# A change to a kernel

A Trainium2 kernel in raw Bass. Each change is traced through the code before it is run; then its result is given, and at the end why.

## The inputs

From the reference program:

~~~python
D_MODEL = 2048
BATCH = 1
SEQ = 256
DEPTH = 1
DEC_BATCH = 8
DEC_SEQ = 16
PAST_LEN = 128
CHUNK = 64
HEAD_DIM = 128
FOX_HEADS = 8
FOX_WIDTH = FOX_HEADS * HEAD_DIM
GDN_HEADS = 8
GDN_DK = 128
GDN_DV = 128
GDN_QK_WIDTH = GDN_HEADS * GDN_DK
GDN_V_WIDTH = GDN_HEADS * GDN_DV
GDN_CONV_CH = 2 * GDN_QK_WIDTH + GDN_V_WIDTH
CONV_W = 4
MIX_WIDTH = FOX_WIDTH + GDN_V_WIDTH
IN_SPLITS = (FOX_WIDTH, FOX_WIDTH, FOX_WIDTH, FOX_HEADS,
             GDN_QK_WIDTH, GDN_QK_WIDTH, GDN_V_WIDTH, GDN_HEADS, GDN_HEADS, GDN_V_WIDTH)
IN_COLS = sum(IN_SPLITS)
QBLK = 128
D_FF = ((8 * D_MODEL + 3 * 256 - 1) // (3 * 256)) * 256
DEEPNORM_ALPHA = (2 * DEPTH) ** 0.25
DEEPNORM_BETA = (8 * DEPTH) ** -0.25
FGATE_BIAS_MEAN = 2.0
DT_MIN = 0.001
DT_MAX = 0.1
LN_EPS = 1e-5
RMS_EPS = 1e-6
L2_EPS = 1e-6
kernel_name = 'hybrid_fox_gdn_streaming_encoder_step'
~~~

The reference program's inputs, by name, type and shape:

~~~text
x_prompt: float32 [1, 256, 2048]
x_sample: float32 [8, 16, 2048]
cache_fox_k: float32 [1, 8, 128, 8, 128]
cache_fox_v: float32 [1, 8, 128, 8, 128]
cache_fox_logf: float32 [1, 8, 128, 8]
state_gdn: float32 [1, 8, 8, 128, 128]
state_gdn_conv: float32 [1, 8, 3, 3072]
ln_in_g: float32 [2048]
ln_in_b: float32 [2048]
w_in: float32 [1, 2048, 7192]
fox_f_bias: float32 [1, 8]
fox_norm_w: float32 [1, 128]
gdn_conv_w: float32 [1, 4, 3072]
gdn_a_log: float32 [1, 8]
gdn_dt_bias: float32 [1, 8]
gdn_norm_w: float32 [1, 128]
w_out: float32 [1, 2048, 2048]
ln_mix_g: float32 [1, 2048]
ln_mix_b: float32 [1, 2048]
ffn_w_gate: float32 [1, 2048, 5632]
ffn_w_up: float32 [1, 2048, 5632]
ffn_w_down: float32 [1, 5632, 2048]
ln_ffn_g: float32 [1, 2048]
ln_ffn_b: float32 [1, 2048]
~~~

## The kernel

This version passes the check below. Parts that the changes do not touch are left out, as marked.

~~~python
from contextlib import ExitStack
import numpy as np
import concourse.bass as bass
from concourse import mybir
F32 = mybir.dt.float32
F32R = mybir.dt.float32r
I32 = mybir.dt.int32
ALU = mybir.AluOpType
ACT = mybir.ActivationFunctionType
AX = mybir.AxisListType.X
P = 128
D = 2048
TT = 3
TOK = TT * P
HEADS = 8
HD = 128
NB = 8
NQ = 16
DFF = 5632
KD = D // P
CW = 512
# ... lines 22 to 27 left out
TAP = 4
# ... lines 29 to 47 left out
G_END = G_DN1 + NCB * NP_DN[1]
C_ID, C_ONE, C_LP, C_LS, C_UP, C_US = (P * n for n in range(6))
C_MP = 6 * P
# ... lines 51 to 56 stand in the diff
STORE_AT = 12
HIDDEN_AT = (4, 7, 10)
GDN_LEVEL = 23
C_BM = C_LV + LEVELS * P
NC = C_BM + NB
def constants():
    i = np.arange(P)
    row, col = i[:, None], i[None, :]
    same = row // NQ == col // NQ
# ... lines 66 to 71 left out
    c[:, C_US:C_US + P] = (row > col) & same
    c[:, C_MP + P:C_MP + 2 * P] = np.where(col <= row, 0, NEG)
# ... lines 74 to 80 stand in the diff
    def __init__(self, program):
        self.program, self.at = program, next(program)
# ... lines 83 to 85 left out
def encoder_layer(nc, x_prompt, x_sample, cache_k, cache_v, cache_logf, state_gdn, state_conv, ln_in_g, ln_in_b,
# ... lines 87 to 92 left out
    def sem(name):
        if name not in sems:
# ... lines 95 to 101 stand in the diff
    def gate_event(step):
        return sem(next(name for name, steps in GATE_STEPS.items() if step in steps))
    def gate_count(step):
        return next(steps.index(step) + 1 for steps in GATE_STEPS.values() if step in steps)
# ... lines 106 to 108 left out
    def sb(ctx, name, shape, dt=F32):
        return ctx.enter_context(nc.sbuf_tensor(name, shape, dt))
    with top:
# ... lines 112 to 118 left out
        cn = sb(top, "cn", [P, NC])
        bank = [top.enter_context(nc.psum_tensor(f"bank{n}", [P, 512], F32)) for n in range(8)]
        halves = raw[:].rearrange("p a c -> p (a c)")
        gb_last = (halves[:, 0:D], halves[:, D:2 * D])
        ident, ones = cn[:, C_ID:C_ID + P], cn[:, C_ONE:C_ONE + P]
# ... lines 124 to 138 left out
        def plain_parts(w, row, c0, slot, dmas=1):
            part = CW // dmas
# ... lines 141 to 253 left out
        def x_evac_act(act, r, norm):
            act.wait_ge(sem("x_ps"), ROUNDS * norm + r + 1)
            dst, src = x_evac(r, aT_hi)
            nc.scalar.activation(dst, src, ACT.Copy).then_inc(sem("x_high"), 1)
        def x_evac_dve(dve, r, norm):
            dve.wait_ge(sem("x_high"), ROUNDS * norm + r + 1)
            lo, src = x_evac(r, aT_lo)
            nc.vector.tensor_tensor(lo, src, x_evac(r, aT_hi)[0], ALU.subtract).then_inc(sem("x_low"), 1)
# ... lines 262 to 278 left out
        mid = ExitStack()
        with mid:
# ... lines 281 to 283 left out
            work_b = sb(mid, "work_b", [P, 2 * NB * HD])
            gb = (work_a[:, 0:D], work_b[:, 0:D])
# ... lines 286 to 292 stand in the diff
            eL = sb(mid, "eL", [P, 2 + NB, HEADS])
            beta = sb(mid, "beta", [P, TT, HEADS])
# ... lines 295 to 300 stand in the diff
            with ExitStack() as ctx:
                wg = sb(ctx, "wg", [P, KD, 24])
# ... lines 303 to 316 left out
                cwraw = sb(ctx, "cwraw", [TAP * 24, P])
# ... lines 318 to 320 left out
                def gates_pe(pe):
# ... lines 322 to 327 left out
                    last.then_inc(gate_event("st_ps"), 1)
                    pe.wait_ge(gate_event("wg_low"), gate_count("wg_low"))
# ... lines 330 to 334 left out
                    last.then_inc(gate_event("g_ps"), 1)
                    yield 20
                    pe.wait_ge(gate_event("gT"), gate_count("gT"))
                    for t in range(TT):
                        last = nc.tensor.transpose(bank[4][:, t * 24:t * 24 + 24], gT[:, t * P:(t + 1) * P],
                                                   ident[0:24, 0:24])
# ... lines 341 to 346 stand in the diff
                        for j, (l, r) in enumerate(pairs):
                            ins = nc.tensor.matmul(sums_ps[:, col:col + r.free_size()], l, r,
# ... lines 349 to 356 left out
                    for t in range(2):
                        sums(S_TP + 8 * t, [(ones, gl[:, t, :])])
# ... lines 359 to 370 stand in the diff
                    nc.scalar.activation(wg_hi[:], wg[:], ACT.Copy).then_inc(gate_event("wg_high"), 1)
                    nc.scalar.activation(ea[:], alog[:], ACT.Exp).then_inc(gate_event("ea"), 1)
                    yield 17
                    act.wait_ge(gate_event("g_ps"), gate_count("g_ps"))
                    nc.scalar.activation(gT[:], bank[3][0:24, 0:TOK], ACT.Copy).then_inc(gate_event("gT"), 1)
                    yield 20
                    act.wait_ge(gate_event("mag"), gate_count("mag"))
                    nc.scalar.activation(mag[:], mag[:], ACT.Exp, scale=-1.0).then_inc(gate_event("emag"), 1)
                    act.wait_ge(gate_event("emag"), gate_count("emag"))
                    nc.scalar.activation(mag[:], mag[:], ACT.Ln, bias=1.0).then_inc(gate_event("lnmag"), 1)
                    nc.scalar.activation(beta[:], gate[:, :, 16:24], ACT.Tanh, scale=0.5).then_inc(gate_event("tanhb"), 1)
                    yield 30
                    act.wait_ge(gate_event("sums"), gate_count("sums"))
                    nc.scalar.activation(eG[:], sums_ps[:, S_G:S_G + 24].rearrange("p (t h) -> p t h", t=TT), ACT.Exp)
                    nc.scalar.activation(eR[:], sums_ps[:, S_R:S_R + 24].rearrange("p (t h) -> p t h", t=TT), ACT.Exp)
                    nc.scalar.activation(eL[:], sums_ps[:, S_TP:S_CC].rearrange("p (t h) -> p t h", h=HEADS), ACT.Exp)\
                        .then_inc(gate_event("exps"), 1)
                def gates_dve(dve):
                    yield 0
                    dve.wait_ge(gate_event("wg_high"), gate_count("wg_high"))
                    nc.vector.tensor_tensor(wg_lo[:], wg[:], wg_hi[:], ALU.subtract).then_inc(gate_event("wg_low"), 1)
                    dve.wait_ge(gate_event("st_ps"), gate_count("st_ps"))
                    for j in range(2):
# ... lines 394 to 399 stand in the diff
                    link(dve, nc.vector.tensor_tensor(
                        gate[:], bank[4][:, 0:72].rearrange("p (t c) -> p t c", t=TT), bias, ALU.add))
                    link(dve, nc.vector.tensor_scalar(gate[:, :, 0:8], gate[:, :, 0:8], -1.0, None, ALU.mult))
                    nc.vector.scalar_tensor_tensor(out=mag[:], in0=gate[:, :, 0:16], scalar=-1.0,
                                                   in1=gate[:, :, 0:16], op0=ALU.mult, op1=ALU.max)\
                        .then_inc(gate_event("mag"), 1)
                    yield 24
                    dve.wait_ge(gate_event("lnmag"), gate_count("lnmag"))
                    link(dve, nc.vector.scalar_tensor_tensor(out=soft[:], in0=gate[:, :, 0:16], scalar=0.0,
                                                             in1=mag[:], op0=ALU.max, op1=ALU.add))
                    nc.vector.tensor_scalar(lf[:], soft[:, :, 0:8], -1.0, None, ALU.mult).then_inc(gate_event("lf_ready"), 1)
                    dve.wait_ge(gate_event("ea"), gate_count("ea"))
# ... lines 412 to 414 left out
                    nc.vector.tensor_tensor(
                        glb[:], gl[:, 2, :].unsqueeze(1).broadcast_to([P, NB, HEADS]),
                        cn[:, C_BM:C_BM + NB].unsqueeze(2).broadcast_to([P, NB, HEADS]), ALU.mult)\
                        .then_inc(gate_event("gl_ready"), 1)
                    dve.wait_ge(gate_event("tanhb"), gate_count("tanhb"))
# ... lines 420 to 423 left out
                    dve.wait_ge(gate_event("exps"), gate_count("exps"))
# ... lines 425 to 431 left out
                    nc.vector.tensor_copy(ccache[:], sums_ps[:, S_CC:S_CC + 64].rearrange("p (b h) -> p b h", b=NB))
                    link(dve, nc.vector.tensor_reduce(tsum[:], tsel[:].rearrange("p b h -> p h b"), AX, ALU.add))
# ... lines 434 to 441 stand in the diff
                    load_gb(sp, gb, ln_in_g, ln_in_b)
                    sp.dma_start(x_res[:, 1, :], x_prompt[0, P:2 * P, :]).then_inc(sem("x_in1"), 16)
# ... lines 444 to 450 left out
                def start_pool(pool):
                    pool.dma_start(cn[:], const_in).then_inc(sem("consts"), 16)
# ... lines 453 to 472 left out
                    pool_wait(pool, gate_event("lf_ready"), gate_count("lf_ready"))
# ... lines 474 to 506 left out
                def start_pe(pe):
# ... lines 508 to 510 left out
                    gemm(pe, G_FOX, NP_IN, aT_hi, aT_lo, 0, 3 * HD, ACC, "acc", 0, first=True,
                         between=Course(gates_pe(pe)))
# ... lines 513 to 518 stand in the diff
                fbuf = sb(ctx, "fbuf", [P, TT, 3 * HD])
                kc, vc = (work_b[:, n * NB * HD:(n + 1) * NB * HD].rearrange("p (b c) -> p b c", b=NB) for n in (0, 1))
# ... lines 521 to 532 left out
                fo = sb(ctx, "fo", [P, TT, HD])
                fsq = sb(ctx, "fsq", [P, TT, HD])
# ... lines 535 to 546 stand in the diff
                    yield 2
                    pe.wait_ge(sem("f_buf"), TT * (h + 1))
# ... lines 549 to 588 left out
                    nc.tensor.transpose(b7[:, 0:P], sc[:, 2, 0:P], ident).then_inc(sem("f_pT_ps1"), 1)
# ... lines 590 to 601 left out
                    last.then_inc(sem("f_o_ps"), 1)
# ... lines 603 to 610 left out
                    def W(name):
                        act.wait_ge(sem(name), h + 1)
# ... lines 613 to 637 left out
                def fox_dve(dve, h):
                    def W(name):
                        dve.wait_ge(sem(name), h + 1)
                    own = [0]
                    def after(ins):
                        own[0] += 1
                        ins.then_inc(sem("f_own"), 1)
                        dve.wait_ge(sem("f_own"), F_OWN * h + own[0])
# ... lines 646 to 722 left out
                def fox_pool(pool):
# ... lines 724 to 726 left out
                    def store(h, last):
# ... lines 728 to 734 left out
                        if not last:
                            pool_wait(pool, sem("f_kcT_ps1"), h + 1)
                            load_cache(kc, cache_k, h + 1, "kc_in")
                            pool_wait(pool, sem("f_o_ps"), h + 1)
# ... lines 739 to 765 left out
            with ExitStack() as ctx:
                early = sb(ctx, "early", [P, 3 * SEG * (NQ + 3)])
                ext = early[:].rearrange("p (a s q) -> p a s q", a=3, s=SEG)
                A, B, T = (early[:, n * TOK:(n + 1) * TOK].rearrange("p (t c) -> p t c", t=TT) for n in range(3))
                cv = work_a[:, 0:3 * TOK].rearrange("p (a c) -> p a c", a=3)
                R, vn, oq = (cv[:, n, :].rearrange("p (t c) -> p t c", t=TT) for n in range(3))
                nq = work_a[:, 3 * TOK:].rearrange("p (a t c) -> p a t c", a=3, t=TT)
                ke = sb(ctx, "ke", [P, TT, HD])
                gT2 = sb(ctx, "g_kqT", [P, 2, TOK])
                dec = sb(ctx, "dec", [P, TT, P])
                go = dec
                U = sb(ctx, "U", [P, TT, P])
# ... lines 778 to 786 stand in the diff
                nrs = sb(ctx, "nrs", [P, 2, TT])
                npol = sb(ctx, "npol", [P, 2, TT])
                grs = sb(ctx, "grs", [P, TT])
                zg = gbuf[:, :, 0:HD]
                kTn, qTn = gT2[:, 0, :], gT2[:, 1, :]
                cvb = (b3, b4, b5)
                lv = [cn[:, C_LV + n * P:C_LV + (n + 1) * P] for n in range(LEVELS)]
                def n_tiles(level):
                    return TT if (1 << level) < NQ else 2
                def tl(x, t, c=P):
                    return x[:, t * c:(t + 1) * c]
                def gdn_pe(pe, h):
                    def W(name):
                        pe.wait_ge(sem(name), h + 1)
                    def L(name, n, per_head):
                        pe.wait_ge(sem(name), per_head * h + n)
                    yield 2
                    pe.wait_ge(sem("g_buf"), TT * (h + 1))
# ... lines 805 to 817 stand in the diff
                    yield 19
                    W("g_nq")
# ... lines 820 to 822 left out
                    W("g_nk")
                    for t in range(TT):
# ... lines 825 to 833 stand in the diff
                    for t in range(TT):
                        last = nc.tensor.matmul(tl(b7, t), tl(qTn, t), tl(kTn, t), start=True, stop=True)
# ... lines 836 to 908 stand in the diff
                        last = nc.tensor.transpose(tl(b6, t), go[:, t, :], ident)
                    last.then_inc(sem("g_oT_ps"), 1)
                def gdn_act(act, h):
                    def W(name):
                        act.wait_ge(sem(name), h + 1)
                    def L(name, n, per_head):
                        act.wait_ge(sem(name), per_head * h + n)
                    yield 2
                    for a in range(3):
                        yield 2 + a
                        L("g_raw_ps", a + 1, 3)
                        nc.scalar.activation(ext[:, a, :, 3:], cvb[a][:, 0:TOK].rearrange("p (s q) -> p s q", q=NQ),
                                             ACT.Copy).then_inc(sem("g_ext"), 1)
                        nc.scalar.activation(cv[:, a, :], cvb[a][:, 0:TOK], ACT.Copy,
                                             scale=cw[:, bass.ds((TAP - 1) * 24 + a * 8 + h, 1)])\
# ... lines 924 to 936 left out
                    for t in range(TT):
                        last = nc.scalar.activation(nq[:, 0, t, :], tl(b6, t), ACT.Copy, scale=nrs[:, 0, t:t + 1])
# ... lines 939 to 963 stand in the diff
                    W("g_S1_ps")
                    nc.scalar.activation(S1[:], b4[:, 0:P], ACT.Copy).then_inc(sem("g_S1"), 1)
                    yield 48
                    W("g_oT_ps")
                    nc.scalar.activation(mixT_hi[:, bass.ds(h + HEADS, 1), :], b6[:, 0:TOK].unsqueeze(1), ACT.Copy,
                                         scale=nwg2[:]).then_inc(sem("g_mix_hi"), 1)
                def gdn_dve(dve, h):
                    V = nc.vector
                    def W(name):
                        dve.wait_ge(sem(name), h + 1)
                    def L(name, n, per_head):
                        dve.wait_ge(sem(name), per_head * h + n)
                    own = [0]
                    def after(ins):
                        own[0] += 1
                        ins.then_inc(sem("g_own"), 1)
                        L("g_own", own[0], G_OWN)
# ... lines 981 to 988 stand in the diff
                        out = cv[:, a, :].rearrange("p (s q) -> p s q", q=NQ)
                        for r in range(TAP - 1):
                            w = cw[:, bass.ds(r * 24 + a * 8 + h, 1)]
                            ins = V.scalar_tensor_tensor(out=out, in0=ext[:, a, :, r:r + NQ], scalar=w, in1=out,
# ... lines 993 to 995 left out
                            else:
                                ins.then_inc(sem("g_sum"), 1)
# ... lines 998 to 1003 left out
                    for a, f in ((0, 1.0 * HD), (1, 1.0)):
                        ins = V.tensor_scalar(nss[:, a, :], nss[:, a, :], f, 4e-6 * f, ALU.mult, ALU.add)
# ... lines 1006 to 1008 left out
                    for t in range(TT):
                        ins = V.tensor_scalar(nq[:, 1, t, :], tl(b7, t), nrs[:, 1, t:t + 1], None, ALU.mult)
                    ins.then_inc(sem("g_nk"), 1)
                    yield 17
                    L("g_tok_ps", 3, 3)
                    for t in range(TT):
                        ins = V.tensor_scalar(nq[:, 2, t, :], tl(b3, t), col(bhalf, t), None, ALU.mult)
# ... lines 1016 to 1022 stand in the diff
                        m = C_MP if t < 2 else C_MS
                        ins = V.scalar_tensor_tensor(out=dec[:, t, :], in0=tl(b3, t), scalar=col(Gc, t),
                                                     in1=cn[:, m + P:m + 2 * P], op0=ALU.add, op1=ALU.add)
                    ins.then_inc(sem("g_decin"), 1)
                    W("g_dec"), W("g_kk_ps")
                    for t in range(TT):
                        ins = V.scalar_tensor_tensor(out=A[:, t, :], in0=tl(b6, t), scalar=col(beta, t),
                                                     in1=dec[:, t, :], op0=ALU.mult, op1=ALU.mult)
                    after(ins)
                    after(V.tensor_tensor(B, A, lv[0].unsqueeze(1).broadcast_to([P, TT, P]), ALU.mult))
                    V.tensor_tensor(T, ident.unsqueeze(1).broadcast_to([P, TT, P]), B, ALU.subtract)\
# ... lines 1034 to 1063 stand in the diff
                                           op0=ALU.mult, op1=ALU.add)
                    V.tensor_scalar(oq[:, 1, :], b5[:, P:2 * P], col(eG, 1), None, ALU.mult).then_inc(sem("g_R1"), 1)
                    yield 41
                    W("g_v1_ps")
# ... lines 1068 to 1075 stand in the diff
                    after(ins)
                    after(V.tensor_scalar(gss[:], gss[:], 1.0 / HD, 1e-6, ALU.mult, ALU.add))
                    rsqrt(grs[:], gss[:], pol[:], after)
                    W("g_zg")
                    for t in range(TT):
                        ins = V.scalar_tensor_tensor(out=go[:, t, :], in0=go[:, t, :], scalar=grs[:, t:t + 1],
                                                     in1=zg[:, t, :], op0=ALU.mult, op1=ALU.mult)
                    ins.then_inc(sem("g_o"), 1)
                    W("g_S2_ps"), W("g_S1")
# ... lines 1085 to 1093 stand in the diff
                                           scalar=nwg2[:], in1=mixT_hi[:, bass.ds(h + HEADS, 1), :], op0=ALU.mult,
                                           op1=ALU.subtract).then_inc(sem("g_mix"), 1)
# ... lines 1096 to 1101 left out
                def gdn_pool(pool, h):
                    G = nc.gpsimd
                    def W(name):
                        pool_wait(pool, sem(name), h + 1)
# ... lines 1106 to 1118 left out
                    for b in range(NB):
                        pool.dma_start(
                            o_cs[0, b].rearrange("r (a g c) -> r a g c", a=3, c=HD)[:, :, bass.ds(h, 1), :]
                            .rearrange("r a o c -> r a (o c)"),
                            gbuf[(b + 1) * NQ - 3:(b + 1) * NQ, 2, 0:3 * HD].rearrange("p (a c) -> p a c", a=3))\
# ... lines 1124 to 1139 stand in the diff
                def store_state(eng, h):
                    eng.wait_ge(sem("g_state"), h + 2)
# ... lines 1142 to 1151 left out
                def gdn_sp(sp):
# ... lines 1153 to 1171 left out
                    sp.wait_ge(sem("g_mix"), HEADS + 1)
                    load_gb(sp, gb, ln_mix_g[0], ln_mix_b[0])
                    sp.wait_ge(sem("g_rows_out"), 16 * (NB + 1) * HEADS)
# ... lines 1175 to 1196 left out
                def out_evac(dve, blk, c, t, scale):
                    wait_acc(dve, "acc", blk, t, G_OUT_FOX + NP_HALF * (blk - 2 * HEADS + 1))
                    xs = x_res[:, t, bass.ds(c * CW, CW)]
                    nc.vector.scalar_tensor_tensor(out=xs, in0=xs, scalar=scale, in1=bank[t][:, :], op0=ALU.mult,
                                                   op1=ALU.add).then_inc(sem("acc_free"), 1)
# ... lines 1202 to 1207 stand in the diff
                    for n in range(NCB * NP_HALF):
                        c, m = divmod(n, NP_HALF)
# ... lines 1210 to 1221 left out
                def gdn_stage_pe(pe):
# ... lines 1223 to 1229 left out
                    pe.wait_ge(sem("g_mix"), HEADS + 1)
# ... lines 1231 to 1254 left out
        with ExitStack() as ctx:
# ... lines 1256 to 1273 left out
            def hidden_pe(pe, j, last=False):
                for t in range(TT):
# ... lines 1276 to 1278 left out
                    for k in range(4):
                        ins = nc.tensor.transpose(bank[6 + t % 2][:, k * P:(k + 1) * P],
# ... lines 1281 to 1498 left out
~~~

## The check

Each version is built for the chip and then run in the instruction-level simulator with its race detector on. The run must end, and the outputs must be finite and agree with the reference within bounds. A version can fail by a data race, a semaphore race, a deadlock, NaN or inf, wrong values, a read of memory that it has not written, or a refusal by the build. The simulator fills memory that was never written with NaN and refuses most reads of bytes that still belong to an earlier tile.

## Change 1, to the kernel above

~~~diff
--- before.py
+++ after.py
@@ -51,6 +51,7 @@
 C_MS = C_MP + 2 * P
 C_LV = C_MS + 2 * P
 LEVELS = 7
+SAMPLE_LEVELS = 4
 F_OWN = 14
 G_OWN = 32
 GDN_TOK = (11, 14, 17)
@@ -74,7 +75,8 @@
     c[:, C_MS + P:C_MS + 2 * P] = np.where((col <= row) & same, 0, NEG)
     for n in range(LEVELS):
         s = 1 << n
-        c[:, C_LV + n * P:C_LV + (n + 1) * P] = (row // (2 * s) == col // (2 * s)) & (row // s % 2 == 1) & (col // s % 2 == 0)
+        below = (row // (2 * s) == col // (2 * s)) & (row // s % 2 == 1) & (col // s % 2 == 0)
+        c[:, C_LV + n * P:C_LV + (n + 1) * P] = below if n == 0 else below.T
     c[:, C_BM:C_BM + NB] = row // NQ == np.arange(NB)[None, :]
     return c
 class Course:
@@ -95,7 +97,7 @@
             sems[name] = top.enter_context(nc.semaphore(name))
         return sems[name]
     GATE_STEPS = {
-        "gates_pe": ("st_ps", "g_ps", "gate_ps", "sums", "cT_ps"),
+        "gates_pe": ("st_ps", "g_ps", "gate_ps", "sums"),
         "gates_act": ("wg_high", "ea", "gT", "emag", "lnmag", "tanhb", "exps"),
         "gates_dve": ("wg_low", "mag", "lf_ready", "gl_ready", "c_ready"),
     }
@@ -286,7 +288,6 @@
             gate = sb(mid, "gate", [P, TT, 24])
             cfox = sb(mid, "cfox", [P, TT, HEADS])
             ccache = sb(mid, "ccache", [P, NB, HEADS])
-            nGT = sb(mid, "nGT", [HEADS, TOK])
             Gc = sb(mid, "Gc", [P, TT, HEADS])
             eG = sb(mid, "eG", [P, TT, HEADS])
             eR = sb(mid, "eR", [P, TT, HEADS])
@@ -295,6 +296,7 @@
             bhalf = sb(mid, "bhalf", [P, TT, HEADS])
             nbe = sb(mid, "nbe", [P, TT, HEADS])
             cprev = sb(mid, "cprev", [P, 24, NB * 3])
+            parity = sb(mid, "parity", [P, 2])
             nwg = sb(mid, "nwg", [P, 1])
             nwg2 = sb(mid, "nwg2", [P, 1])
             gbuf = sb(mid, "gbuf", [P, TT, CW])
@@ -341,6 +343,7 @@
                     last.then_inc(gate_event("gate_ps"), 1)
                     yield 30
                     pe.wait_ge(gate_event("gl_ready"), gate_count("gl_ready"))
+                    nc.tensor.transpose(bank[4][:, 128:128 + TAP * 24], cwraw[:], ident[0:TAP * 24, 0:TAP * 24])
                     LP, LS = cn[:, C_LP:C_LP + P], cn[:, C_LS:C_LS + P]
                     UP, US = cn[:, C_UP:C_UP + P], cn[:, C_US:C_US + P]
                     def sums(col, pairs):
@@ -359,12 +362,6 @@
                     sums(S_TS, [(ones, glb[:].rearrange("p b h -> p (b h)"))])
                     sums(S_CC, [(LP, lc[:].rearrange("p b h -> p (b h)"))])
                     sums(S_CT, [(ones, lc[:].rearrange("p b h -> p (b h)"))]).then_inc(gate_event("sums"), 1)
-                    nc.tensor.transpose(bank[4][:, 128:128 + TAP * 24], cwraw[:], ident[0:TAP * 24, 0:TAP * 24])
-                    yield 38
-                    pe.wait_ge(gate_event("c_ready"), gate_count("c_ready"))
-                    for t in range(TT):
-                        last = nc.tensor.transpose(bank[7][0:HEADS, t * P:(t + 1) * P], Gc[:, t, :], ident)
-                    last.then_inc(gate_event("cT_ps"), 1)
                 def gates_act(act):
                     yield 0
                     act.wait_ge(sem("small"), 16 * 11)
@@ -394,6 +391,8 @@
                         nc.vector.tensor_copy(
                             cprev[:].rearrange("p (g c) r -> p c g r", g=2)[:, 6 * j:6 * j + 6],
                             bank[6 + j][:, 0:288].rearrange("p (c g r) -> p c g r", c=6, g=2))
+                    nc.vector.tensor_reduce(parity[:], cn[:, C_BM:C_BM + NB].rearrange("p (j a) -> p a j", a=2), AX,
+                                            ALU.add)
                     yield 20
                     dve.wait_ge(gate_event("gate_ps"), gate_count("gate_ps"))
                     bias = gbias[:].unsqueeze(1).broadcast_to([P, TT, 24])
@@ -434,8 +433,6 @@
                     nc.vector.tensor_tensor(cfox[:, 2, :], sums_ps[:, S_C + 16:S_C + 24], tsum[:], ALU.add)\
                         .then_inc(gate_event("c_ready"), 1)
                     yield 38
-                    dve.wait_ge(gate_event("cT_ps"), gate_count("cT_ps"))
-                    nc.vector.tensor_scalar(nGT[:], bank[7][0:HEADS, 0:TOK], -1.0, None, ALU.mult)
                     nc.vector.tensor_copy(cw[:], bank[4][:, 128:128 + TAP * 24])
                 def start_sp(sp):
                     sp.dma_start(x_res[:, 0, :], x_prompt[0, 0:P, :]).then_inc(sem("x_in0"), 16)
@@ -513,6 +510,12 @@
             b3, b4, b5, b6, b7 = bank[3:8]
             def tiles(ap, n=TT):
                 return ap.rearrange("p (t c) -> p t c", t=n)
+            def by_parity(x):
+                return x.rearrange("p (a x) -> p a x", a=2)[:, :, 0:P].rearrange("p a (j x) -> p a j x", j=4)[:, :, :, 0:NQ]
+            def of_parity(ps):
+                return ps.rearrange("p (j a i) -> p a j i", j=4, a=2)
+            def pairs():
+                return [(a, j, slice(32 * j, 32 * j + 32)) for a in range(2) for j in range(4)]
             def per_token(x, h, n=TT):
                 return x[:, 0:n, bass.ds(h, 1)].broadcast_to([P, n, HD])
             with ExitStack() as ctx:
@@ -535,12 +538,6 @@
                 fss = sb(ctx, "fss", [P, TT])
                 frs = sb(ctx, "frs", [P, TT])
                 qT, kT = qkT[:, 0, :], qkT[:, 1, :]
-                def by_parity(x):
-                    return x.rearrange("p (a x) -> p a x", a=2)[:, :, 0:P].rearrange("p a (j x) -> p a j x", j=4)[:, :, :, 0:NQ]
-                def of_parity(ps):
-                    return ps.rearrange("p (j a i) -> p a j i", j=4, a=2)
-                def pairs():
-                    return [(a, j, slice(32 * j, 32 * j + 32)) for a in range(2) for j in range(4)]
                 def fox_pe(pe, h):
                     def W(name):
                         pe.wait_ge(sem(name), h + 1)
@@ -778,9 +775,10 @@
                 qkd = sb(ctx, "qkd", [P, TT, P])
                 Z = qkd
                 qkdT = sb(ctx, "qkdT", [P, TT, P])
-                S, vm = (work_b[:, n * NB * HD:(n + 1) * NB * HD].rearrange("p (b c) -> p b c", b=NB) for n in (0, 1))
-                flat = work_b[:, NB * HD:]
-                ngh, ksT = flat[0:HEADS, 0:TOK], flat[:, 512:768].rearrange("p (a c) -> p a c", a=2)
+                S = work_b[:, 0:NB * HD].rearrange("p (b c) -> p b c", b=NB)
+                vm = work_b[:, NB * HD:NB * HD + 2 * HD].rearrange("p (a c) -> p a c", a=2)
+                kqm = work_b[:, NB * HD + 2 * HD:NB * HD + 2 * HD + 4 * (P + NQ)].rearrange("p (n c) -> p n c", n=2)
+                gcol = sb(ctx, "gcol", [P, TT])
                 S1 = sb(ctx, "S1", [P, HD])
                 gss = sb(ctx, "gss", [P, TT])
                 nss = sb(ctx, "nss", [P, 2, TT])
@@ -805,13 +803,15 @@
                     for a in range(3):
                         yield 2 + a
                         if a == 0:
-                            W("g_state"), W("g_mix")
+                            W("g_state")
                         for t in range(TT):
                             last = nc.tensor.transpose(tl(cvb[a], t), gbuf[:, t, a * HD:(a + 1) * HD], ident)
                         last.then_inc(sem("g_raw_ps"), 1)
                     for a, bk in enumerate((b6, b7, b3)):
                         yield GDN_TOK[a]
                         L("g_cv", a + 1, 3)
+                        if a == 0:
+                            W("g_mix")
                         for t in range(TT):
                             last = nc.tensor.transpose(tl(bk, t), tl(cv[:, a, :], t), ident)
                         last.then_inc(sem("g_tok_ps"), 1)
@@ -825,9 +825,10 @@
                         last = nc.tensor.transpose(tl(b5, t), nq[:, 1, t, :], ident)
                     last.then_inc(sem("g_kT_ps"), 1)
                     yield 21
-                    W("g_qT"), W("g_kT"), W("g_ngh"), W("g_nv")
-                    nc.tensor.matmul(b3[:, 0:TOK], ones[0:HEADS, :], ngh, start=True, stop=True)\
-                        .then_inc(sem("g_dec_ps"), 1)
+                    W("g_qT"), W("g_kT"), W("g_gcol"), W("g_nv")
+                    for t in range(TT):
+                        last = nc.tensor.transpose(tl(b3, t), gcol[:, t:t + 1].broadcast_to([P, P]), ident)
+                    last.then_inc(sem("g_dec_ps"), 1)
                     for t in range(TT):
                         last = nc.tensor.matmul(tl(b6, t), tl(kTn, t), tl(kTn, t), start=True, stop=True)
                     last.then_inc(sem("g_kk_ps"), 1)
@@ -836,73 +837,88 @@
                     last.then_inc(sem("g_qk_ps"), 1)
                     yield 22
                     pe.wait_ge(sem("g_S_in"), 16 * (h + 1))
-                    for b in range(NB):
-                        last = nc.tensor.matmul(b4[:, 0:2 * P].rearrange("p (a c) -> p a c", a=2)[:, :, b * NQ:(b + 1) * NQ],
-                                                S[:, b, :], gT2[:, :, 2 * P + b * NQ:2 * P + (b + 1) * NQ],
-                                                start=True, stop=True)
-                    last.then_inc(sem("g_ksT_ps"), 1)
+                    for n in range(2):
+                        for a, j, c in pairs():
+                            last = nc.tensor.matmul(b4[c, n * P:(n + 1) * P], kqm[:, n, a * P + 32 * j:a * P + 32 * j + 32],
+                                                    S[:, 2 * j + a, :], start=(a == 0), stop=(a == 1))
+                    last.then_inc(sem("g_ks_ps"), 1)
                     yield 24
                     W("g_T1")
-                    for t in range(TT):
-                        last = nc.tensor.transpose(tl(b5, t), T[:, t, :], ident)
-                    last.then_inc(sem("g_U1_ps"), 1)
+                    nc.tensor.transpose(tl(b5, 0), T[:, 0, :], ident).then_inc(sem("g_U1a_ps"), 1)
+                    for t in (1, 2):
+                        last = nc.tensor.transpose(tl(b6, t), T[:, t, :], ident)
+                    last.then_inc(sem("g_U1b_ps"), 1)
                     W("g_qkd")
                     for t in range(TT):
                         last = nc.tensor.transpose(tl(b3, t), qkd[:, t, :], ident)
                     last.then_inc(sem("g_qkdT_ps"), 1)
-                    W("g_ksT")
-                    for a in range(2):
-                        last = nc.tensor.transpose(b7[:, a * P:(a + 1) * P], ksT[:, a, :], ident)
-                    last.then_inc(sem("g_ks_ps"), 1)
                     for n in range(1, LEVELS):
                         yield GDN_LEVEL + 2 * n
-                        L("g_U", n, LEVELS), L("g_B", n, LEVELS - 1)
-                        for t in range(n_tiles(n)):
-                            last = nc.tensor.matmul(tl(b6, t), B[:, t, :], U[:, t, :], start=True, stop=True)
-                        last.then_inc(sem("g_Z_ps"), 1)
+                        L("g_Ua", n, LEVELS)
+                        if n == 1:
+                            W("g_oq2")
+                        nc.tensor.matmul(tl(b4, 0), A[:, 0, :], U[:, 0, :], start=True, stop=True)\
+                            .then_inc(sem("g_Za_ps"), 1)
                         if n > 1:
-                            for t in range(n_tiles(n)):
-                                last = nc.tensor.transpose(tl(b4, t), U[:, t, :], ident)
-                            last.then_inc(sem("g_T_ps"), 1)
+                            nc.tensor.transpose(tl(b5, 1), U[:, 0, :], ident).then_inc(sem("g_Ta_ps"), 1)
+                        L("g_Ub", n, LEVELS)
+                        for t in range(1, n_tiles(n)):
+                            last = nc.tensor.matmul(tl(b6, t), A[:, t, :], U[:, t, :], start=True, stop=True)
+                        last.then_inc(sem("g_Zb_ps"), 1)
+                        if n > 1:
+                            for t in range(1, n_tiles(n)):
+                                last = nc.tensor.transpose(b7[:, (t - 1) * P:t * P], U[:, t, :], ident)
+                            last.then_inc(sem("g_Tb_ps"), 1)
+                        if n == SAMPLE_LEVELS:
+                            W("g_R2"), W("g_qkdT")
+                            nc.tensor.matmul(tl(b3, 0), U[:, 2, :], R[:, 2, :], start=True, stop=True)\
+                                .then_inc(sem("g_v2_ps"), 1)
                         yield GDN_LEVEL + 2 * n + 1
-                        L("g_Z", n, LEVELS - 1)
+                        L("g_Za", n, LEVELS - 1)
                         if n > 1:
-                            L("g_Tl", n - 1, LEVELS - 2)
-                        for t in range(n_tiles(n)):
-                            last = nc.tensor.matmul(tl(b5, t), T[:, t, :], Z[:, t, :], start=True, stop=True)
-                        last.then_inc(sem("g_UZ_ps"), 1)
+                            L("g_Ta", n - 1, LEVELS - 2)
+                        nc.tensor.matmul(tl(b5, 0), T[:, 0, :], Z[:, 0, :], start=True, stop=True)\
+                            .then_inc(sem("g_UZa_ps"), 1)
+                        L("g_Zb", n, LEVELS - 1)
+                        if n > 1:
+                            L("g_Tb", n - 1, LEVELS - 2)
+                        for t in range(1, n_tiles(n)):
+                            last = nc.tensor.matmul(tl(b7, t + 1), T[:, t, :], Z[:, t, :], start=True, stop=True)
+                        last.then_inc(sem("g_UZb_ps"), 1)
+                        if n == SAMPLE_LEVELS + 1:
+                            W("g_v2")
+                            nc.tensor.matmul(tl(b3, 2), qkdT[:, 2, :], vn[:, 2, :], start=True, stop=True)
                     yield 38
-                    L("g_U", LEVELS, LEVELS), W("g_R2"), W("g_qkdT")
-                    nc.tensor.matmul(tl(b6, 0), U[:, 0, :], nq[:, 2, 0, :], start=True, stop=True)
-                    nc.tensor.matmul(tl(b6, 2), U[:, 2, :], R[:, 2, :], start=True, stop=True)\
-                        .then_inc(sem("g_v02_ps"), 1)
+                    L("g_Ua", LEVELS, LEVELS)
+                    nc.tensor.matmul(tl(b6, 0), U[:, 0, :], nq[:, 2, 0, :], start=True, stop=True)\
+                        .then_inc(sem("g_v0_ps"), 1)
                     yield 39
-                    W("g_v02"), W("g_ke")
+                    W("g_v0"), W("g_ke")
                     nc.tensor.matmul(tl(b4, 0), ke[:, 0, :], vn[:, 0, :], start=True, stop=True)\
                         .then_inc(sem("g_S1_ps"), 1)
-                    nc.tensor.matmul(tl(b7, 0), qkdT[:, 0, :], vn[:, 0, :], start=True, stop=True)
-                    nc.tensor.matmul(tl(b7, 2), qkdT[:, 2, :], vn[:, 2, :], start=True, stop=True)
+                    nc.tensor.matmul(tl(b3, 0), qkdT[:, 0, :], vn[:, 0, :], start=True, stop=True)
                     yield 40
                     W("g_S1")
                     nc.tensor.matmul(b5[:, 0:P], tl(kTn, 1), S1[:], start=True, stop=True)
                     nc.tensor.matmul(b5[:, P:2 * P], tl(qTn, 1), S1[:], start=True, stop=True)\
                         .then_inc(sem("g_ks1_ps"), 1)
                     yield 41
-                    W("g_R1")
+                    L("g_Ub", LEVELS, LEVELS), W("g_R1")
                     nc.tensor.matmul(tl(b6, 0), U[:, 1, :], R[:, 1, :], start=True, stop=True)\
                         .then_inc(sem("g_v1_ps"), 1)
                     yield 42
+                    def streams(j):
+                        rows = slice(32 * j, 32 * j + 32)
+                        return nc.tensor.matmul((b7, b5)[j % 2][:, j // 2 * 2 * P:(j // 2 + 1) * 2 * P], ke[rows, 2, :],
+                                                vm[rows].rearrange("p a c -> p (a c)"), start=True, stop=True)
                     W("g_vm")
-                    nc.tensor.matmul(b3[:, :], ke[:, 2, :], vm[:, 0:4, :].rearrange("p b c -> p (b c)"), start=True,
-                                     stop=True)
+                    streams(0), streams(1)
                     W("g_v1")
-                    nc.tensor.matmul(tl(b7, 1), qkdT[:, 1, :], vn[:, 1, :], start=True, stop=True)\
+                    nc.tensor.matmul(tl(b3, 1), qkdT[:, 1, :], vn[:, 1, :], start=True, stop=True)\
                         .then_inc(sem("g_o_ps"), 1)
                     nc.tensor.matmul(b4[:, 0:P], ke[:, 1, :], vn[:, 1, :], start=True, stop=True)\
                         .then_inc(sem("g_S2_ps"), 1)
-                    W("g_R1")
-                    nc.tensor.matmul(b5[:, :], ke[:, 2, :], vm[:, 4:8, :].rearrange("p b c -> p (b c)"), start=True,
-                                     stop=True).then_inc(sem("g_Ss_ps"), 1)
+                    streams(2), streams(3).then_inc(sem("g_Ss_ps"), 1)
                     yield 47
                     W("g_o")
                     for t in range(TT):
@@ -939,25 +955,35 @@
                     last.then_inc(sem("g_nq"), 1)
                     yield 19
                     W("g_qT_ps")
-                    nc.scalar.activation(qTn, b4[:, 0:TOK], ACT.Copy).then_inc(sem("g_qT"), 1)
+                    nc.scalar.activation(qTn, b4[:, 0:TOK], ACT.Copy)
+                    act.wait_ge(sem("g_zero"), 1)
+                    nc.scalar.activation(by_parity(kqm[:, 1, :]), of_parity(tl(b4, 2)), ACT.Copy).then_inc(sem("g_qT"), 1)
                     yield 21
                     W("g_decin")
                     nc.scalar.activation(dec[:], dec[:], ACT.Exp).then_inc(sem("g_dec"), 1)
-                    yield 22
-                    W("g_ksT_ps")
-                    nc.scalar.activation(ksT, b4[:, 0:2 * P].rearrange("p (a c) -> p a c", a=2), ACT.Copy)\
-                        .then_inc(sem("g_ksT"), 1)
                     yield 24
-                    W("g_U1_ps")
-                    nc.scalar.activation(U[:], tiles(b5[:, 0:TOK]), ACT.Copy).then_inc(sem("g_U"), 1)
+                    W("g_U1a_ps")
+                    nc.scalar.activation(U[:, 0, :], tl(b5, 0), ACT.Copy).then_inc(sem("g_Ua"), 1)
+                    W("g_U1b_ps")
+                    nc.scalar.activation(U[:, 1:3, :], tiles(b6[:, P:TOK], 2), ACT.Copy).then_inc(sem("g_Ub"), 1)
                     W("g_qkdT_ps")
                     nc.scalar.activation(qkdT[:], tiles(b3[:, 0:TOK]), ACT.Copy).then_inc(sem("g_qkdT"), 1)
                     for n in range(2, LEVELS):
                         yield GDN_LEVEL + 2 * n
                         m = n_tiles(n)
-                        L("g_T_ps", n - 1, LEVELS - 2)
-                        nc.scalar.activation(T[:, 0:m, :], tiles(b4[:, 0:m * P], m), ACT.Copy)\
-                            .then_inc(sem("g_Tl"), 1)
+                        L("g_Ta_ps", n - 1, LEVELS - 2)
+                        nc.scalar.activation(T[:, 0, :], tl(b5, 1), ACT.Copy).then_inc(sem("g_Ta"), 1)
+                        L("g_Tb_ps", n - 1, LEVELS - 2)
+                        nc.scalar.activation(T[:, 1:m, :], tiles(b7[:, 0:(m - 1) * P], m - 1), ACT.Copy)\
+                            .then_inc(sem("g_Tb"), 1)
+                        if n == 2:
+                            W("g_ks_ps")
+                        for b in range(2 * n - 4, min(2 * n - 2, NB)):
+                            yield GDN_LEVEL + 2 * n + b % 2
+                            last = nc.scalar.activation(S[:, b, :], S[:, b, :], ACT.Copy,
+                                                        scale=eL[:, 2 + b, bass.ds(h, 1)])
+                            if b == NB - 1:
+                                last.then_inc(sem("g_Sdec"), 1)
                     act.wait_ge(sem("g_rows_out"), 16 * (NB + 1) * (h + 1))
                     nc.scalar.activation(zg, gbuf[:, :, 3 * HD:], ACT.Tanh, scale=0.5).then_inc(sem("g_thz"), 1)
                     yield 39
@@ -981,8 +1007,8 @@
                     def col(x, t):
                         return x[:, t, bass.ds(h, 1)]
                     yield 0
-                    V.tensor_scalar(ngh, nGT[:], cn[0:HEADS, bass.ds(C_ID + h, 1)], None, ALU.mult)\
-                        .then_inc(sem("g_ngh"), 1)
+                    V.tensor_scalar(gcol[:].unsqueeze(2), Gc[:, :, bass.ds(h, 1)], -1.0, None, ALU.mult)\
+                        .then_inc(sem("g_gcol"), 1)
                     for a in range(3):
                         yield 2 + 3 * a
                         L("g_ext", a + 1, 3), L("g_pre", a + 1, 3), L("g_tap", a + 1, 3)
@@ -1016,7 +1042,8 @@
                     ins.then_inc(sem("g_nv"), 1)
                     yield 19
                     W("g_kT_ps")
-                    V.tensor_copy(kTn, b5[:, 0:TOK]).then_inc(sem("g_kT"), 1)
+                    V.tensor_copy(kTn, b5[:, 0:TOK])
+                    V.tensor_copy(by_parity(kqm[:, 0, :]), of_parity(tl(b5, 2))).then_inc(sem("g_kT"), 1)
                     yield 21
                     W("g_dec_ps")
                     for t in range(TT):
@@ -1034,30 +1061,32 @@
                         .then_inc(sem("g_T1"), 1)
                     W("g_qk_ps")
                     V.tensor_tensor(qkd[:], tiles(b7[:, 0:TOK]), dec[:], ALU.mult).then_inc(sem("g_qkd"), 1)
-                    W("g_T1")
-                    V.tensor_tensor(B, A, lv[1].unsqueeze(1).broadcast_to([P, TT, P]), ALU.mult)\
-                        .then_inc(sem("g_B"), 1)
                     yield 24
                     W("g_ks_ps")
-                    V.scalar_tensor_tensor(out=R[:, 2, :], in0=b7[:, 0:P], scalar=col(nbe, 2), in1=nq[:, 2, 2, :],
+                    V.scalar_tensor_tensor(out=R[:, 2, :], in0=tl(b4, 0), scalar=col(nbe, 2), in1=nq[:, 2, 2, :],
                                            op0=ALU.mult, op1=ALU.add).then_inc(sem("g_R2"), 1)
-                    V.tensor_scalar(oq[:, 2, :], b7[:, P:2 * P], col(eG, 2), None, ALU.mult).then_inc(sem("g_oq2"), 1)
+                    V.tensor_scalar(oq[:, 2, :], tl(b4, 1), col(eG, 2), None, ALU.mult).then_inc(sem("g_oq2"), 1)
                     for n in range(1, LEVELS):
                         yield GDN_LEVEL + 2 * n
                         m = n_tiles(n)
-                        L("g_Z_ps", n, LEVELS - 1)
-                        V.tensor_copy(Z[:, 0:m, :], tiles(b6[:, 0:m * P], m)).then_inc(sem("g_Z"), 1)
-                        if n + 1 < LEVELS:
-                            V.tensor_tensor(B, A, lv[n + 1].unsqueeze(1).broadcast_to([P, TT, P]), ALU.mult)\
-                                .then_inc(sem("g_B"), 1)
+                        L("g_Za_ps", n, LEVELS - 1)
+                        V.tensor_tensor(Z[:, 0, :], tl(b4, 0), lv[n], ALU.mult).then_inc(sem("g_Za"), 1)
+                        L("g_Zb_ps", n, LEVELS - 1)
+                        V.tensor_tensor(Z[:, 1:m, :], tiles(b6[:, P:m * P], m - 1),
+                                        lv[n].unsqueeze(1).broadcast_to([P, m - 1, P]), ALU.mult)\
+                            .then_inc(sem("g_Zb"), 1)
+                        if n == SAMPLE_LEVELS:
+                            W("g_v2_ps")
+                            V.tensor_copy(vn[:, 2, :], tl(b3, 0)).then_inc(sem("g_v2"), 1)
                         yield GDN_LEVEL + 2 * n + 1
-                        L("g_UZ_ps", n, LEVELS - 1), L("g_U", n, LEVELS)
-                        V.tensor_tensor(U[:, 0:m, :], U[:, 0:m, :], tiles(b5[:, 0:m * P], m), ALU.subtract)\
-                            .then_inc(sem("g_U"), 1)
+                        L("g_UZa_ps", n, LEVELS - 1), L("g_Ua", n, LEVELS)
+                        V.tensor_tensor(U[:, 0, :], U[:, 0, :], tl(b5, 0), ALU.subtract).then_inc(sem("g_Ua"), 1)
+                        L("g_UZb_ps", n, LEVELS - 1), L("g_Ub", n, LEVELS)
+                        V.tensor_tensor(U[:, 1:m, :], U[:, 1:m, :], tiles(b7[:, 2 * P:(m + 1) * P], m - 1), ALU.subtract)\
+                            .then_inc(sem("g_Ub"), 1)
                     yield 38
-                    W("g_v02_ps")
-                    V.tensor_copy(vn[:, 0, :], tl(b6, 0))
-                    V.tensor_copy(vn[:, 2, :], tl(b6, 2)).then_inc(sem("g_v02"), 1)
+                    W("g_v0_ps")
+                    V.tensor_copy(vn[:, 0, :], tl(b6, 0)).then_inc(sem("g_v0"), 1)
                     yield 40
                     W("g_ks1_ps")
                     V.scalar_tensor_tensor(out=R[:, 1, :], in0=b5[:, 0:P], scalar=col(nbe, 1), in1=nq[:, 2, 1, :],
@@ -1068,8 +1097,8 @@
                     V.tensor_copy(vn[:, 1, :], tl(b6, 0)).then_inc(sem("g_v1"), 1)
                     yield 42
                     W("g_o_ps"), W("g_oq2")
-                    V.tensor_copy(go[:, 0, :], tl(b7, 0))
-                    after(V.tensor_tensor(go[:, 1:3, :], oq[:, 1:3, :], tiles(b7[:, P:3 * P], 2), ALU.add))
+                    V.tensor_copy(go[:, 0, :], tl(b3, 0))
+                    after(V.tensor_tensor(go[:, 1:3, :], oq[:, 1:3, :], tiles(b3[:, P:3 * P], 2), ALU.add))
                     for t in range(TT):
                         ins = V.scalar_tensor_tensor(out=R[:, t, :], in0=go[:, t, :], scalar=1.0, in1=go[:, t, :],
                                                      op0=ALU.mult, op1=ALU.mult, accum_out=gss[:, t:t + 1])
@@ -1085,9 +1114,10 @@
                     V.scalar_tensor_tensor(out=S1[:], in0=S1[:], scalar=eL[:, 1, bass.ds(h, 1)], in1=b4[:, 0:P],
                                            op0=ALU.mult, op1=ALU.add)
                     W("g_Ss_ps"), W("g_Sdec")
-                    V.tensor_tensor(S[:, 0:4, :], S[:, 0:4, :], tiles(b3[:, :], 4), ALU.add)
-                    V.tensor_tensor(S[:, 4:8, :], S[:, 4:8, :], tiles(b5[:, :], 4), ALU.add)\
-                        .then_inc(sem("g_state"), 1)
+                    for v, bk in enumerate((b7, b5)):
+                        part = S.rearrange("p (u v w) c -> p u v (w c)", u=2, v=2)[:, :, v, :]
+                        ins = V.tensor_tensor(part, part, tiles(bk[:, :], 2), ALU.add)
+                    ins.then_inc(sem("g_state"), 1)
                     yield 48
                     W("g_mix_hi")
                     V.scalar_tensor_tensor(out=mixT_lo[:, bass.ds(h + HEADS, 1), :], in0=b6[:, 0:TOK].unsqueeze(1),
@@ -1124,16 +1154,14 @@
                             .then_inc(sem("g_rows_out"), 16)
                     W("g_nk")
                     G.tensor_tensor(ke[:], nq[:, 1], per_token(eR, h), ALU.mult).then_inc(sem("g_ke"), 1)
-                    W("g_ksT_ps")
-                    G.tensor_tensor(S[:], S[:], per_token(eL[:, 2:, :], h, NB), ALU.mult).then_inc(sem("g_Sdec"), 1)
+                    W("g_v2")
+                    G.tensor_tensor(vm, vn[:, 2, :].unsqueeze(1).broadcast_to([P, 2, HD]),
+                                    parity[:].unsqueeze(2).broadcast_to([P, 2, HD]), ALU.mult)\
+                        .then_inc(sem("g_vm"), 1)
                     W("g_thz")
                     G.tensor_scalar(zg, zg, 1.0, None, ALU.add).then_inc(sem("g_zg1"), 1)
                     W("g_zg1")
                     G.tensor_tensor(zg, zg, gbuf[:, :, 3 * HD:], ALU.mult).then_inc(sem("g_zg"), 1)
-                    W("g_v02")
-                    G.tensor_tensor(vm[:], vn[:, 2, :].unsqueeze(1).broadcast_to([P, NB, HD]),
-                                    cn[:, C_BM:C_BM + NB].unsqueeze(2).broadcast_to([P, NB, HD]), ALU.mult)\
-                        .then_inc(sem("g_vm"), 1)
                 def load_state(eng, h):
                     eng.dma_start(S[:], state_gdn[0, :, bass.ds(h, 1)].rearrange("b o k v -> k b (o v)"))\
                         .then_inc(sem("g_S_in"), 16)
@@ -1202,6 +1230,8 @@
                 def gdn_stage_dve(dve):
                     dve.sem_inc(sem("g_state"), 1)
                     dve.sem_inc(sem("g_mix"), 1)
+                    dve.wait_ge(sem("f_o_ps"), HEADS)
+                    nc.vector.memset(kqm, 0.0).then_inc(sem("g_zero"), 1)
                     with dve.Fori(0, HEADS - 1) as i:
                         dve_block(dve, G_GDN + NP_IN, i, NP_IN, Course(gdn_dve(dve, i)))
                     mixer = Course(gdn_dve(dve, HEADS - 1))
~~~

### Trace

1. Hunks, in order.
- Constants: `SAMPLE_LEVELS = 4`; `lv[n]` transposed for n ≥ 1; `cT_ps` and `nGT` removed; `parity` [P,2] added.
- `gates_pe`: `cwraw` transpose into bank 4 moved ahead of the sums; `c_ready` wait and bank 7 transposes removed.
- `gates_dve`: `parity` reduce added; `cT_ps` wait removed.
- `by_parity`, `of_parity`, `pairs` moved outward.
- `work_b` recut into `S`, `vm`, `kqm`; `gcol` added.
- `gdn_pe`: `g_mix` wait moved; decay row by transpose; `g_ks_ps` by column tiles; levels split into a/b chains over b4–b7; outputs in b3; `streams`.
- `gdn_act`: `kqm[:,1]` copy, split U/T copies, scaling of `S`.
- `gdn_dve`: `gcol`, `kqm[:,0]`, masked Z, state add.
- `gdn_pool`: `vm` after `g_v2`.
- `gdn_stage_dve`: memset of `kqm`, `g_zero`.

2. Gates. Does the moved transpose meet the DVE read of `bank[4][:, 0:72]`? It follows `gl_ready`, raised after that linked read. The `cw` copy follows `exps`, which follows `sums`, raised by a later matmul; the Trainium skill, "TensorE: Matmul & The Clock Gate", states that matmuls complete in program order. `sums` stays count 4. The removed `c_ready` wait also held later PE writes behind DVE reads of `sums_ps`; `fox_pe` starts with a wait on `f_buf`, and the line that raises it is left out. `parity[p,a]` sums `C_BM` columns 2j+a, and Pool reads it after `g_v2`, a later DVE increment.

3. `kqm` layout. It spans `work_b` 1280 to 1856 of 2048, `vm` 1024 to 1280, 288 columns per n. `by_parity` writes at 144a+32j+[0,16). PE reads 128a+32j+[0,32).
- a=0, j=0: data at 0–15, zeros at 16–31.
- a=1, j=0: reads 128–159, zeros at 128–143, data at 144–159.
- a=1, j=3: reads 224–255, data at 240–255.

Output row 32j+16a+i thus gets batch 2j+a, matching `S[:, 2*j + a, :]`. The zeros come from the memset, held behind `f_o_ps` ≥ 8 for the aliased `vc`. ACT waits `g_zero`. The DVE copy into `kqm[:,0]` follows the memset on one engine, with waits on later DVE completions (`g_own`) between; the `rsqrt` lines there are left out.

4. Accumulation in b4. For n=0 the four `start=True` matmuls sit in quadrants 0, 32, 64, 96, then a=1 adds. The Trainium skill, "PSUM — Partial Sum Buffer", states that groups in different quadrants of a bank are independent and that a first matmul clears bits only. n=1 starts after n=0 is complete, so columns 0–127 keep their data. The writes follow `g_qT` (last ACT read of b4), `g_kT` and `g_S_in`.

5. Values. The transpose of `gcol[:, t]` broadcast gives out[c, tok] = −G[tok], the same as the old `ones`·`ngh`. Old Z = (A∘below)ᵀU. U is block diagonal at size s, so in Z[i,j] = Σₖ A[k,i]U[k,j] the index k shares the block of j; the mask becomes below[j,i], which is `below.T`. `lv[0]` still masks A directly and is untransposed. `n_tiles` is 3 for n = 1..3; `g_Ub` = 4 at n=4 is the ACT copy plus three updates, so `U[:, 2, :]` is final for `g_v2_ps`.

6. Counts per head. `g_Ua`, `g_Ub`: 1+6 = 7 = LEVELS. `g_Za*`, `g_Zb*`, `g_UZ*`: 6. `g_Ta*`, `g_Tb*`: 5. The ACT increment of `g_Ua` precedes the DVE ones through Za_ps → Za → UZa_ps, so each value has one source. The `S` loop covers b = 0,1 (n=2), 2,3, 4,5, 6,7 (n=5), and `range(8, 8)` at n=6; `g_Sdec` rises once. No `after` is added or removed, so `G_OWN` stands.

7. Banks through the levels.
- b4: n=1 waits `g_oq2`, the last DVE read of ks; n>1 follows `g_Za` n−1.
- b5: `g_U1a_ps` write after `g_kT`; the transpose to tile 1 after `g_Ua` n, the DVE read of tile 0; UZa after `g_Ta` n−1, the ACT read.
- b6: `g_U1b_ps` write after `g_T1`, which follows the kk read through `after(ins)`; Zb after `g_Ub` n and `g_Zb` n−1.
- b7: n=1 UZb follows `g_qkd`; transposes follow `g_Ub` n; UZb follows `g_Tb`; `tl(b7, 3)` ends at 512.
- b3: decay write after `g_nv`; qkdT write after `g_qkd`; v2 after `g_qkdT`; tile 2 after `g_v2`.

No bank is shared by two engines without a wait.

8. SBUF in the levels. `Z` aliases `qkd`: its first write follows `g_Za_ps` 1, later on PE than the `qkd` transposes. `T[:,0]` is rewritten after `g_Ta_ps`, which follows `g_Ua` n and hence the UZa read. `U` is updated after `g_UZ*_ps`, later than its transposes. ACT scales `S` only after `g_ks_ps`, and the DVE add waits `g_Sdec`. Each hazard has its wait.

9. Tail. v0 writes b6 under `g_Ua` 7 alone; the last b6 read is `g_Zb` 6, already awaited. ks1 writes b5 after `g_Ua` 7. `streams(0)` writes b7 after `g_Ub` 7 and `g_Tb` 5; `streams(1)` writes b5 after `g_R1`. DVE reads b3 after `g_o_ps`, while PE goes on to b4, b7, b5 only. Stream j lands in bank j%2, half j//2; `part` indexes b = 4u+2v+w with v the bank and u the half, so j = 2u+v and b = 2j+w. This agrees with `vm`.

10. Row tiles. Do two row tiles write one bank together? The Trainium skill, "PSUM — Partial Sum Buffer", warns against it. Adjacent streams alternate b7 and b5. Streams 0 and 2 share b7, and 1 and 3 share b5, but two 128-row matmuls lie between the pairs, each occupying every row group, and matmuls start and end in order. Operands and outputs start at partitions 0, 32, 64, 96, the allowed positions, with `ke[rows]` and `vm[rows]` aligned.

11. Moved `g_mix`. The early transposes write b3, b4, b5 under `g_state`, raised after the previous head's DVE reads of b3 (`go`), b4 (`S1`), b7 and b5. `g_mix` covers b6, first written at `GDN_TOK[0]` behind the moved wait. ACT's writes to `cv` follow `g_raw_ps`, after `g_state`, `g_vm` and `g_Ss_ps` of the previous head. `gcol` is rewritten after DVE has seen `g_dec_ps`.

12. Deadlock. PE at 25 needs `g_oq2` (DVE, 24); at 31 `g_qkdT` (ACT, 24); at 34 `g_v2` (DVE, 31). Pool waits `g_v2` before `g_thz` (ACT, 35), and PE needs `g_vm` at 42. Every producer sits at an earlier or equal step, with no cycle in the printed lines.

13. Weighing. No certain fault came out of the printed lines. The riskiest new access is `streams(2)` into b7 after `streams(0)` from another row tile, closed by the `g_o_ps` and `g_S2_ps` matmuls between them. Next come the zero-step operand of the decay transpose, on whose legality the Trainium skill does not say, and the removed `c_ready` wait. The forecast is a pass.

Verdict before the run: it passes the check (chance of passing: 66 in 100).

### Result

The version failed with a data race.

~~~text
PsumBankConflict: PSUM bank conflict (core 0): PE WRITE(bank7) and the earlier PE WRITE(bank7) both use PSUM bank 7, partitions 0-31, and nothing orders them: the earlier instruction is PE instruction #2050 and engine PE is only synchronized with PE instructions through #2046. PSUM collision: two Tensor Engine matmuls from different row tiles (stationary operands at SBUF partitions 0 and 64, tiling mode 32x128) write the same PSUM bank quadrant (partitions 0-127 and 0-127) without ordering. The PE array runs different row tiles of one tiling mode concurrently; on trn2 this is NRT error 1004 (PSUM_COLLISION) at 4 or more fp32 columns per matmul and silently wrong sums at 1-2 columns.
Prior Instruction I-7772 :  PE Matmult wait:S[g_vm]>=R[PE_tmp_7389] out=[dt.float32@bank7_set:[[512, 128], [1, 256]]] in=[dt.float32@work_b_set+1024:[[2048, 32], [1, 256]], dt.float32@ke_set+256:[[384, 32], [1, 128]]] start_tensor_calc=True stop_tensor_calc=True tile_size=(32, 128) tile_position=(0, 0) 
Current Instruction I-7777 :  PE Matmult out=[dt.float32@bank7_set+256:[[512, 128], [1, 256]]] in=[dt.float32@work_b_set+132096:[[2048, 32], [1, 256]], dt.float32@ke_set+24832:[[384, 32], [1, 128]]] start_tensor_calc=True stop_tensor_calc=True tile_size=(32, 128) tile_position=(64, 0) 
~~~

## Trying a fix

Both instructions are `streams` matmuls: the earlier is `streams(0)` (tile_position (0, 0), bank 7 columns 0-255), the current one `streams(2)` (tile_position (64, 0), `bank7_set+256`). Each writes partitions 0-127 from a different row tile of mode 32x128. PE is synchronized only through #2046, and `streams(0)` is #2050: its last wait, `W("g_v1")`, covers only the v1 matmul issued before the streams. The full-row matmuls between them supply queue order, not a completion wait. `streams(1)` and `streams(3)` make the same slip in `b5`. The added `streams(2), streams(3)` line sets it off. One repair is to let PE see both first streams finished. `g_S2_ps`, raised by a later PE matmul, covers both banks with one wait and no new semaphore.

~~~diff
--- before.py
+++ after.py
@@ -919,4 +919,5 @@
                     nc.tensor.matmul(b4[:, 0:P], ke[:, 1, :], vn[:, 1, :], start=True, stop=True)\
                         .then_inc(sem("g_S2_ps"), 1)
+                    W("g_S2_ps")
                     streams(2), streams(3).then_inc(sem("g_Ss_ps"), 1)
                     yield 47
~~~

`g_S2_ps` rises once per head on a matmul issued after `streams(0)` and `streams(1)`, and matmuls complete in order, so the wait for h + 1 orders both banks. Its producer is already issued, so no cycle arises, and no count changes. The remaining risk is a second fault hidden behind this stop, in the state add, the next head's early transposes or a left-out line; the printed waits cover the accesses traced there. Chance of passing: 84 in 100.

The patched version passed the check.

The pass confirms that one wait orders both bank pairs; b5 was not tested alone, and the patched version was not run on a chip. The patch cures the fault with more order than needed: PE also waits out the `g_o_ps` and `g_S2_ps` matmuls; an increment on `streams(1)` with a PE wait for it before `streams(2)` would do. "its last wait, `W("g_v1")`" is false of `streams(0)`: that is PE's last wait before `streams(2)`.

## Why change 1 failed

The deciding rule is in the Trainium skill, "PSUM — Partial Sum Buffer": software must synchronize different row tiles that access one bank, and disjoint columns do not help. Before the change the two matmuls took all 128 rows of `ke[:, 2, :]`, so these lines had no row tiles.

Harm on a chip is unsettled: the skill reports error 1004 for overlapping row tiles, and nothing run here shows whether the two full-array matmuls between the pairs prevent the overlap.

The trace in hindsight. Step 10 found the right pair and dismissed it: "two 128-row matmuls lie between the pairs, each occupying every row group, and matmuls start and end in order." It assumed that intervening full-array matmuls make `streams(2)` start after `streams(0)` has finished. The check does not take in-order start and end for that, and the page cited in that same step demands synchronization by software between row tiles. The printed code showed the gap: `streams(0), streams(1)` carries no `then_inc`, and in the printed lines of the failing version PE never waits on `g_o_ps` or `g_S2_ps`.

Step 13 repeated the error: "closed by the `g_o_ps` and `g_S2_ps` matmuls between them". Its other two doubts, the zero-step operand of the decay transpose and the removed `c_ready` wait, stand in the patched version, which passed the check.

To carry over. When a change splits a matmul into row tiles (operands sliced at partitions 0, 32, 64, 96), list every pair of matmuls from different row tiles of one tiling mode that write the same quadrant of one PSUM bank. For each pair, look for a PE wait before the later matmul that follows, directly or through another engine, from the completion of the earlier matmul or of one issued between the two, or for an explicit drain on PE between the two; program order and matmuls in between do not count as that wait or drain.
